# A change to a kernel

A Trainium2 kernel in raw Bass. Each change is traced through the code before it is run; then its result is given, and at the end why.

## The inputs

From the reference program:

~~~python
D_MODEL = 1024
BATCH = 1
SEQ = 512
DEPTH = 2
N_Q_HEADS = 8
N_KV_HEADS = 2
HEAD_DIM = 64
Q_GROUP = N_Q_HEADS // N_KV_HEADS
WINDOW = 128
BLOCK = 128
ROPE_THETA = 500000.0
ROT_DIM = HEAD_DIM // 4
ATTN_WIDTH = N_Q_HEADS * HEAD_DIM
KV_WIDTH = N_KV_HEADS * HEAD_DIM
NEG_INF = -1e30
CONV_WIDTH = D_MODEL // 2
CONV_K = 3
SSM_WIDTH = D_MODEL // 2
SSM_GROUP = 16
SSM_GROUPS = SSM_WIDTH // SSM_GROUP
SSM_STATE = 64
DT_MIN = 1e-3
DT_MAX = 1e-1
N_BRANCH = 3
GATE_WIDTH = N_BRANCH * D_MODEL
FFN_HIDDEN = -(-8 * D_MODEL // (3 * 256)) * 256
NORM_EPS = 1e-6
IN_SIZES = (ATTN_WIDTH, KV_WIDTH, KV_WIDTH, CONV_WIDTH, CONV_WIDTH, CONV_WIDTH, SSM_WIDTH, GATE_WIDTH)
IN_COLS = sum(IN_SIZES)
IN_SPLITS = tuple(int(v) for v in np.cumsum(IN_SIZES)[:-1])
DEPTH_2 = 1
ROPE_THETA_2 = 10000.0
EPS = 1e-6
ATTN_SCALE = HEAD_DIM ** -0.5
Q_BLOCK = 128
DSA_HEADS = 8
DSA_Q_RANK = 256
DSA_KV_RANK = 128
IDX_HEADS = 8
IDX_DIM = 64
DSA_TOPK_MAX = 256
NSA_HEADS = 8
CMP_BLOCK = 32
def setup_inputs(seed=0):
    out = dict(first_inputs(seed))
    for name, value in second_inputs(seed + 1).items():
        if name != "x":
            out[name + "_2"] = value
    return out
def setup_inputs(seed=0):
    import zlib
    import numpy as np
    out = dict(_drawn_inputs(seed))
    spreads = {}
    factors = {'b_gate': 5.421,
     'attn_sinks': 5.668,
     'ssm_a_re': 8.0,
     'ssm_b_re': 3.407,
     'ssm_b_im': 3.439,
     'ssm_c_re': 3.399,
     'ssm_c_im': 3.379,
     'ssm_log_dt': 2.7,
     'norm1_g_2': 3.794,
     'dsa_cq_g_2': 5.085,
     'dsa_ckv_g_2': 8.0,
     'idx_k_ln_g_2': 5.493,
     'idx_k_ln_b_2': 6.147,
     'dsa_qn_g_2': 8.0,
     'dsa_kn_g_2': 8.0,
     'nsa_cmp_pe_2': 8.0,
     'nsa_qn_g_2': 8.0,
     'nsa_kn_g_2': 8.0,
     'norm2_g_2': 8.0,
     'mem_norm_g_2': 8.0,
     'xq_norm_g_2': 8.0,
     'xk_norm_g_2': 8.0,
     'norm3_g_2': 9.64}
    for name, (base, spread) in spreads.items():
        noise = np.random.default_rng([zlib.crc32(name.encode()), seed]).standard_normal(out[name].shape)
        drawn = base * np.exp(spread * noise) if base else spread * noise
        out[name] = __import__('jax').numpy.asarray(drawn.astype(out[name].dtype))
    for name, factor in factors.items():
        out[name] = (out[name] * factor).astype(out[name].dtype)
    return out
~~~

## The kernel

This version passes the check below. Parts that the changes do not touch are left out, as marked.

~~~python
import math
from contextlib import ExitStack
import concourse.bass as bass
import numpy as np
from concourse import mybir
F32 = mybir.dt.float32
F32R = mybir.dt.float32r
ALU = mybir.AluOpType
ACT = mybir.ActivationFunctionType
AX_X = mybir.AxisListType.X
P = 128
SEQ = 512
NB = SEQ // P
D_MODEL = 1024
KD = D_MODEL // P
# ... lines 16 to 20 left out
FFN_CHUNKS = [(0, 8), (8, 8), (16, 6)]
# ... lines 22 to 26 left out
SSM_STATE = 64
# ... lines 28 to 37 left out
MEM = 256
UNITS_SW = 16
XHEADS = 4
# ... lines 41 to 46 stand in the diff
FEATURE_TILES = 4
SSM_FIRST, SSM_LAST = -1, 4 * FEATURE_TILES + 2
def mixer_plan(l):
    first = [("u", l, i) for i in range(4)]
    for i in range(4):
        first += [("q", l, i)] + ([("rot", l, i - 1)] if i else [])
    first += [("k", l, 0), ("rot", l, 3), ("v", l, 0), ("rot", l, 4), ("cc", l, 0), ("vt", l), ("cx", l, 0), ("cb", l, 0)]
# ... lines 54 to 60 stand in the diff
                plan.append(("ssm", t))
                t += 1
# ... lines 63 to 83 left out
def job_plan():
    shape = {"u": (8, "act"), "q": (8, "act"), "k": (8, "act"), "v": (8, "act"), "rot": (0, "dve"), "vt": (0, "act"),
             "cc": (8, "act"), "cx": (8, "dve"), "cb": (8, "dve"), "glu": (4, "act"), "g0": (8, "act"), "g1": (8, "act"),
             "g2": (8, "act"), "ao": (4, "dve"), "co": (4, "dve"), "so": (4, "dve")}
    jobs = []
# ... lines 89 to 99 stand in the diff
    for key in PROJECTIONS:
        K = {"kvd": 1, "kd": 1, "iq": 2, "uq": 2}.get(key[0], 8)
        jobs.append((key, K, SEQ, "act"))
    jobs += [(("out2", i), 8, SEQ, "dve") for i in range(KD)]
# ... lines 104 to 110 stand in the diff
    kind = key[0]
    cols = lambda a, c, n=P: a[:, c:c + n]
    both = lambda a, c0, c1: np.concatenate([a[:, c0:c0 + HEAD], a[:, c1:c1 + HEAD]], 1)
    pairs = lambda a: np.concatenate(
        [np.concatenate([a[j * HEAD:(j + 1) * HEAD], a[(j + 4) * HEAD:(j + 5) * HEAD]]) for j in range(4)])
    if kind in ("u", "k", "v", "cc", "cx", "cb"):
        return cols(w["w_in"][key[1]], W_IN_COLS[kind] + P * key[2])
    if kind in ("g0", "g1", "g2"):
# ... lines 119 to 131 left out
    if kind in ("gt", "up"):
        return cols(w["w_ffn_in"][key[1]], P * key[2] + (FFN_TILES * P if kind == "up" else 0))
    if kind == "fo":
        t0, nt = FFN_CHUNKS[key[2]]
# ... lines 136 to 159 left out
    if kind in ("xk", "xv", "xq", "xo"):
# ... lines 161 to 164 left out
        t0, nt = FF2_CHUNKS[key[1]]
# ... lines 166 to 220 left out
        for ft in range(FEATURE_TILES):
# ... lines 222 to 235 left out
CONST_N = _n
# ... lines 237 to 255 left out
        pos = np.arange(SEQ, dtype=np.float32)
# ... lines 257 to 293 left out
        out.append(dict(kind="slc", b=b, j=j, W=(b + 1) * P, k0=0, first=True, last=False))
        out.append(dict(kind="cmp", b=b, j=j, W=CMP_N, k0=0, first=False, last=False))
        out.append(dict(kind="win", b=b, j=j, W=(b + 1) * P, k0=0, first=False, last=True))
# ... lines 297 to 301 left out
    for kind, make in (("nsa", units_nsa), ("dsa", units_dsa)):
# ... lines 303 to 314 left out
        self.eng, self.chain, self.count = eng, chain, {}
    def done(self, ins, sem=None):
        sem = sem or self.chain
        ins.then_inc(sem, 1)
        self.count[sem.name] = self.count.get(sem.name, 0) + 1
        self.eng.wait_ge(sem, self.count[sem.name])
def block_program(nc, wstream, params, ssmp, cmpw, consts, rope2, xT, memT, outT):
    jobs = job_plan()
    weights = [j for j in jobs if j[1]]
    offset, number, taken = {}, {}, {}
    tile_of = {key: n for n, (key, *_) in enumerate(weights)}
    at = 0
    free_count = {"act": 0, "dve": 0}
    for n, (key, K, N, who) in enumerate(jobs):
# ... lines 329 to 331 left out
        taken[key] = (who, free_count[who])
# ... lines 333 to 336 left out
    with ctx:
        def sem(name):
            return ctx.enter_context(nc.semaphore(name))
        base = (nc.sbuf_base + 63) // 64 * 64
        cursor = [base]
        def place(name, shape, dt, at=None):
            size = 4 * int(np.prod(shape[1:]))
            off = cursor[0] if at is None else at
            if at is None:
                cursor[0] += (size + 31) // 32 * 32
            return nc.alloc_sbuf_tensor_at(name, shape, dt, offset=off), off
        X, _ = place("x", [P, KD, SEQ], F32)
        Hh, _ = place("h_hi", [P, KD, SEQ], F32R)
        Hl, _ = place("h_lo", [P, KD, SEQ], F32R)
        Mh, m_at = place("m_hi", [P, KD, SEQ], F32R)
        Ml, _ = place("m_lo", [P, KD, SEQ], F32R)
        Bh, b_at = place("b_hi", [P, 12, SEQ], F32R)
        Bl, _ = place("b_lo", [P, 12, SEQ], F32R)
        R, _ = place("work_m", [P, 2 * KD * SEQ], F32, at=m_at)
        R2, _ = place("work_b", [P, 24 * SEQ], F32, at=b_at)
        raw, _ = place("w_raw", [P, RAW_SLOTS, 8 * P], F32)
        Wh, _ = place("w_hi", [P, SPLIT_SLOTS, 8, P], F32R)
        Wl, _ = place("w_lo", [P, SPLIT_SLOTS, 8, P], F32R)
        CON, _ = place("consts", [P, CONST_N], F32)
# ... lines 361 to 366 stand in the diff
        gtok, _ = place("gate_tok", [P, NB, 24], F32)
        wtok, _ = place("widx_tok", [P, NB, 8], F32)
        m8, _ = place("max8", [P, 8], F32)
        TS, _ = place("small_work", [P, 4448], F32)
        assert cursor[0] <= nc.sbuf_usable_end, (cursor[0], nc.sbuf_usable_end)
        psG = ctx.enter_context(nc.psum_tensor("psG", [P, GEMM_BANKS, SEQ], F32))
        psS = ctx.enter_context(nc.psum_tensor("psS", [P, 2, SEQ], F32))
        psT = ctx.enter_context(nc.psum_tensor("psT", [P, 2, SEQ], F32))
        psO = ctx.enter_context(nc.psum_tensor("psO", [P, SEQ], F32))
# ... lines 376 to 380 left out
        def par(key, i=0, n=1):
            c, _ = pcol[key]
            return PAR[:, c + i:c + i + n]
        eps, sgn, J = par("eps"), par("sgn"), par("J", 0, 9)
        s_raw = [sem(f"weights_landed{i}") for i in range(RAW_SLOTS)]
        s_hi = sem("weights_hi")
        s_split = sem("weights_split")
        s_job = sem("product_done")
        s_took = {"act": sem("product_taken_act"), "dve": sem("product_taken_dve")}
        s_mats = sem("matrices_landed")
        s_in, s_par, s_ssm0, s_rope2 = (sem(n + "_landed") for n in ("consts", "params", "ssm_eigen", "rope2"))
        s_x = [sem(f"x_landed{i}") for i in range(4)]
        s_mem = sem("memory_landed")
        s_ssmp = [sem("ssm_params_landed0"), sem("ssm_params_landed1")]
        s_toep, s_w2 = sem("toeplitz_landed"), sem("swapped_w_landed")
        s_cw = sem("cmp_weights_landed")
        s_out = sem("out_landed")
        c_act, c_dve, c_pool = sem("act_chain"), sem("dve_chain"), sem("pool_chain")
        s_sqk, s_sqm, s_ms, s_sd = sem("squares"), sem("squares_summed"), sem("mean_square"), sem("norm_root")
        s_dg, s_rr = sem("inverse_root_diagonal"), sem("inverse_root_spread")
        s_xs, s_hh, s_h, s_hp = sem("x_scaled"), sem("h_hi_ready"), sem("h_lo_ready_dve"), sem("h_lo_ready_pool")
        s_m, s_kx, s_kxsq, s_kxms, s_xtr, s_vx = (sem("mem_" + n) for n in (
# ... lines 403 to 408 stand in the diff
        v = {n: sem("ssm_" + n) for n in names}
        s_rawt, s_rot, s_rope = sem("rope_in"), sem("rotated"), sem("roped")
        s_vraw, s_vt, s_vtok = sem("v_raw"), sem("v_transposed"), sem("v_tok")
        s_cc, s_cy = sem("conv_cc"), sem("conv_y")
        s_sig, s_merged = sem("gate_sigmoid"), sem("merged")
        s_silu, s_hid = sem("silu"), sem("hidden")
        s_sc, s_masked, s_neg, s_exp = sem("scores"), sem("masked"), sem("neg_max"), sem("exped")
        s_prob, s_tr, s_pt, s_pv, s_oe = (sem(x) for x in ("probs", "probs_t", "probs_t_sb", "pv", "attn_out"))
        s_is, s_ir, s_ia, s_sel = sem("idx_scores"), sem("idx_relu"), sem("idx_added"), sem("selected")
        s_p = {n: sem("post_" + n) for n in ("raw", "cmpin", "cmpo", "cmean", "cen", "sqa", "sqd", "mean", "sd",
                                          "qn", "rot", "rotd", "out", "tok", "toksb")}
        block = ctx.enter_context(nc.Block())
        def work(t, off, shape):
            n = int(np.prod(shape[1:]))
            a = t[0:shape[0], off:off + n]
            if len(shape) == 3:
                a = a.rearrange("p (a b) -> p a b", b=shape[2])
            elif len(shape) == 4:
                a = a.rearrange("p (a b c) -> p a b c", b=shape[2], c=shape[3])
            return a
        qT1, kT1, vt1 = work(R, 0, [P, 4, SEQ]), work(R, 2048, [P, SEQ]), work(R, 2560, [P, NB, P])
        rotC, rotS = work(R, 3072, [P, SSM_G, SSM_C]), work(R, 3584, [P, SSM_G, SSM_C])
        uT = work(R, 4096, [P, 4, SEQ])
# ... lines 432 to 468 left out
        cmpW = work(R2, 6144, [P, CMP_L, P])
        cmpin = work(TS, 0, [P, CMP_L, CMP_N])
# ... lines 471 to 477 stand in the diff
        xraw = work(R2, 3584, [P, 2, MEM])
        mH = Bh[:, 0:4, :].rearrange("p a b -> p (a b)").rearrange("p (k n) -> p k n", n=MEM)
# ... lines 480 to 506 left out
        def moving(key, k):
# ... lines 508 to 512 left out
            if kind == "co":
# ... lines 514 to 520 stand in the diff
            if kind in ("kd", "kvd"):
                return Bh[:, 10, :], Bl[:, 10, :]
            if kind in ("xk", "xv"):
# ... lines 524 to 530 stand in the diff
        last_product = {"norm2": ("out2",), "norm3": ("xo",)}
# ... lines 532 to 539 stand in the diff
            if u["kind"] == "x":
                return (xs if sign > 0 else xneg)[:, 2 * u["j"]:2 * u["j"] + 2, u["b"]]
# ... lines 542 to 557 left out
        for key in PROJECTIONS + [("xq", j) for j in range(4)]:
# ... lines 559 to 655 left out
        def _(pe):
            def free_bank(key):
                n = number[key]
                if n >= GEMM_BANKS:
# ... lines 660 to 671 stand in the diff
                    whi, wlo = Wh[:, w % SPLIT_SLOTS, k, :], Wl[:, w % SPLIT_SLOTS, k, :]
# ... lines 673 to 683 stand in the diff
                    return [(s_m, k + 1)]
# ... lines 685 to 707 left out
            def square_mean(name):
                pe.wait_ge(s_sqm, (KD - 1) * (NORMS[name] + 1))
                blocks = MEM // P if name == "mem" else NB
                for b in range(blocks):
# ... lines 712 to 722 stand in the diff
                    ins = pe.transpose(psT[0:SSM_C, j // 4, (j % 4) * P:(j % 4 + 1) * P], uT[:, ft, j::SSM_T], ident)
# ... lines 724 to 873 left out
            def phase_of(p, phase):
                kind = p["kind"]
                N = CMP_N if kind == "cmpk" and phase != "cmp" else SEQ
# ... lines 877 to 916 left out
                elif phase == "rot":
# ... lines 918 to 923 left out
                    pe.matmul(psS[:, 1, 0:N], rots[2], rt, start=True, stop=True).then_inc(s_p["rot"], 1)
# ... lines 925 to 936 left out
                    ins.then_inc(s_p["tok"], 1)
# ... lines 938 to 944 stand in the diff
                pe.wait_ge(s_kxsq, j + 1)
# ... lines 946 to 949 left out
            def memory_values_transpose(j):
# ... lines 951 to 953 left out
                for i in range(2):
                    ins = pe.transpose(psT[:, 1, i * P:(i + 1) * P],
                                       xraw[:, j % 2, i * P:(i + 1) * P], ident)
# ... lines 957 to 968 stand in the diff
                        pass
                    elif key[0] == "rot":
# ... lines 971 to 973 left out
                    else:
# ... lines 975 to 985 stand in the diff
                            elif t == t0 + 4:
                                spread_root("mem", MEM)
# ... lines 988 to 994 stand in the diff
            memory_keys_mean(0)
            product(("xk", 2))
# ... lines 997 to 1010 left out
            pe.wait_ge(s_p["toksb"], block2_done["toksb"])
# ... lines 1012 to 1030 stand in the diff
        def _(act):
            line = Line(act, c_act)
# ... lines 1033 to 1039 left out
            def from_bank(key):
                n = number[key]
                act.wait_ge(s_job, tile_of[key] + 1)
                return psG[:, n % GEMM_BANKS, 0:jobs[n][2]]
            def round_weights(n):
                if n >= len(weights):
                    return
                K = weights[n][1]
                act.wait_ge(s_raw[n % RAW_SLOTS], 16 * (n // RAW_SLOTS + 1))
                if n >= SPLIT_SLOTS:
                    act.wait_ge(s_job, n - SPLIT_SLOTS + 1)
                hi = Wh[:, n % SPLIT_SLOTS, 0:K, :].rearrange("p k n -> p (k n)")
                act.activation(hi, raw[:, n % RAW_SLOTS, 0:K * P], ACT.Copy).then_inc(s_hi, 1)
            def round_after(key):
                round_weights(tile_of[key] + SPLIT_SLOTS)
            def square(name, k):
# ... lines 1056 to 1059 left out
                elif name == "mem":
                    act.wait_ge(s_mem, 16)
                    cols = MEM
                elif name == "norm1":
                    act.wait_ge(s_fin, k + 1)
                else:
                    act.wait_ge(s_took["dve"], taken[last_product[name] + (k,)][1])
# ... lines 1067 to 1073 stand in the diff
                act.wait_ge(s_ms, NORMS[name] + 1)
                do(act.activation(root_tok[:, 0:blocks], psS[:, 0, 0:blocks], ACT.Sqrt, bias=eps), s_sd)
            def squares_and_root(name):
# ... lines 1077 to 1091 stand in the diff
                do(act.activation(sm[:, 0], eig[:, 2], ACT.Exp), v["dt"])
            def magnitudes(l):
# ... lines 1094 to 1211 left out
            def phase_of(p, phase):
                kind = p["kind"]
                N = CMP_N if kind == "cmpk" else SEQ
                if phase == "mean":
                    act.wait_ge(s_p["mean"], p["mean"])
# ... lines 1217 to 1219 left out
                    scale = {"lat2": 4.0, "lat1": 8.0}.get(kind, 1.0)
                    do(act.activation(roots[p["sd"] % 2][:, 0:N], psT[:, 1, 0:N], ACT.Sqrt, bias=eps, scale=scale), s_p["sd"])
                elif phase == "query":
                    act.wait_ge(s_p["mean"], p["mean"])
                    if kind == "qrms":
# ... lines 1225 to 1231 stand in the diff
                    if kind == "tok":
                        do(act.activation(p["dest"], t, ACT.Copy), s_p["toksb"])
# ... lines 1234 to 1271 left out
            def unit_step(l, i):
# ... lines 1273 to 1275 left out
                if i + 1 < UNITS_SW:
# ... lines 1277 to 1283 stand in the diff
                    bank = from_bank(key)
                    if r >= 2:
                        act.wait_ge(s_rope, r - 1)
                    do(act.activation(rawt[:, r % 2, :], bank, ACT.Copy, scale=HEAD ** -0.5 if kind == "q" else 1.0),
                       s_took["act"])
                    act.sem_inc(s_rawt, 1)
                elif kind == "v":
                    do(act.activation(tmp[:, 2, :], from_bank(key), ACT.Copy), s_took["act"])
                    act.sem_inc(s_vraw, 1)
                elif kind == "vt":
                    act.wait_ge(s_vt, l + 1)
                    bank = psG[:, number[key] % GEMM_BANKS, :]
                    do(act.activation(vt1[:, :, :].rearrange("p a b -> p (a b)"), bank, ACT.Copy), s_took["act"])
                    act.sem_inc(s_vtok, 1)
                elif kind == "cc":
                    bank = from_bank(key)
                    i = key[2]
                    act.wait_ge(*((s_cy, 4 * l + i) if i else (s_rope, 5 * (l + 1))))
                    do(act.activation(tmp[:, 0, :], bank, ACT.Copy), s_took["act"])
                elif kind == "glu":
                    bank = from_bank(key)
                    i = key[2]
                    act.wait_ge(*((v["glu_out"], 4 * l + i) if i else (s_cy, 4 * (l + 1))))
                    do(act.activation(tmp[:, 0, :], bank, ACT.Sigmoid), s_took["act"])
                elif kind in ("g0", "g1", "g2"):
                    bank = from_bank(key)
                    n = gate_number(key)
                    if n >= 2:
                        act.wait_ge(s_sig, n - 1)
                    do(act.activation(rawt[:, n % 2, :], bank, ACT.Sigmoid, bias=par(("b_gate", l), int(kind[1]) * KD + key[2])),
                       s_took["act"])
# ... lines 1315 to 1326 stand in the diff
                for what, key in mixer_plan(l):
                    if what == "ssm":
                        ssm_step(l, key)
                    elif what == "unit":
# ... lines 1331 to 1340 stand in the diff
                else:
# ... lines 1342 to 1345 left out
                for t in range(FFN_TILES):
# ... lines 1347 to 1356 left out
                    if l + 1 < DEPTH:
                        if t == 2:
                            eigen_exp(l + 1)
                        elif t == 5:
# ... lines 1361 to 1372 stand in the diff
            memory_keys_take(1)
# ... lines 1374 to 1390 left out
            act.dma_start(cmpW.rearrange("p a b -> p (a b)"), cmpw[0]).then_inc(s_cw, 16)
# ... lines 1392 to 1408 stand in the diff
                            round_after(("fo2", c, i))
        @block.vector
        def _(dve):
            line = Line(dve, c_dve)
            do = line.done
            def from_bank(key):
                n = number[key]
                dve.wait_ge(s_job, tile_of[key] + 1)
                return psG[:, n % GEMM_BANKS, 0:jobs[n][2]]
            def tt(out, a, b, op, s=None):
                do(dve.tensor_tensor(out, a, b, op), s)
            def stt(out, a, s_, b, op0, op1, s=None):
                do(dve.scalar_tensor_tensor(out, a, s_, b, op0, op1), s)
# ... lines 1422 to 1424 left out
            def split(hi, lo, src, s):
                do(dve.tensor_copy(hi, src))
                tt(lo, src, hi.bitcast(F32), ALU.subtract, s)
            def add_square(name, k):
# ... lines 1429 to 1435 stand in the diff
                dve.wait_ge(s_sd, NORMS[name] + 1)
                do(dve.reciprocal(r, r))
# ... lines 1438 to 1450 stand in the diff
                    dve.wait_ge(s_hh, KD * base + k + 1)
                    dve.tensor_tensor(Hl[:, k], tmp[:, k % 3, :], Hh[:, k].bitcast(F32), ALU.subtract).then_inc(s_h, 1)
                for k in range(KD):
# ... lines 1454 to 1460 stand in the diff
                dve.wait_ge(s_h, KD // 2 * (base + 1))
                dve.wait_ge(s_hp, KD // 2 * (base + 1))
                dve.wait_ge(s_xs, KD * (base + 1))
# ... lines 1464 to 1469 left out
            def residual(key, i, norm=None):
# ... lines 1471 to 1479 stand in the diff
                ts(red, red, big, None, ALU.subtract)
# ... lines 1481 to 1621 left out
            def prepare(l, part):
                scratch = TO.rearrange("p a b -> p (a b)")
                if part == 0:
                    coefficient_angles(l)
                elif part == 1:
                    coefficient_sine()
                elif part == 2:
                    coefficient_cosine()
                elif part == 3:
                    coefficients(l)
                elif part == 4:
                    build_inputs(l * FEATURE_TILES, scratch)
                elif part == 5:
                    build_outputs(l * FEATURE_TILES, scratch)
                    do(dve.memset(TO, 0.0), v["toep_clear"])
# ... lines 1637 to 1686 left out
            def unit_out(u):
# ... lines 1688 to 1692 left out
                if kind == "x":
# ... lines 1694 to 1701 stand in the diff
                tt(lo[:, t, q], psO[:, 0:P], hi[:, t, q].bitcast(F32), ALU.subtract, s_oe)
            def unit_step(l, i):
# ... lines 1704 to 1706 left out
                if i + 1 < UNITS_SW:
# ... lines 1708 to 1714 stand in the diff
                    dest = qT1[:, i] if i < 4 else kT1
# ... lines 1716 to 1718 left out
                elif kind == "cx":
                    i = key[2]
                    dve.wait_ge(s_took["act"], taken["cc", l, i][1])
# ... lines 1722 to 1786 left out
            def phase_of(p, phase):
                kind = p["kind"]
                N = CMP_N if kind == "cmpk" else SEQ
# ... lines 1790 to 1801 left out
                elif phase == "mean":
                    r = roots[p["sd"] % 2][:, 0:N]
                    dve.wait_ge(s_p["sd"], p["sd"])
# ... lines 1805 to 1816 left out
                elif phase == "query":
# ... lines 1818 to 1825 stand in the diff
                        dve.wait_ge(s_p["rot"], p["rot"])
# ... lines 1827 to 1829 left out
                elif phase == "rot":
# ... lines 1831 to 1834 left out
                    dve.wait_ge(s_p["rot"], p["rot"])
# ... lines 1836 to 1853 left out
            def project(ps):
                for new, old in waves(ps):
# ... lines 1856 to 1859 left out
                    if new and new["kind"] in ("cmpk", "cmpv"):
# ... lines 1861 to 1876 stand in the diff
                    if what == "ssm":
                        ssm_step(l, key)
                    elif what == "unit":
# ... lines 1880 to 1894 stand in the diff
                        elif l == DEPTH - 1 and at == 4:
# ... lines 1896 to 1903 stand in the diff
                        residual(("fo", l, c, i), i, NEXT_NORM[l] if c == len(FFN_CHUNKS) - 1 else None)
# ... lines 1905 to 1910 left out
            dve.wait_ge(s_p["toksb"], block2_done["toksb"])
# ... lines 1912 to 1929 stand in the diff
def cmp_weights(a):
# ... lines 1931 to 1939 left out
    for key, K, _, _ in (job for job in job_plan() if job[1]):
# ... lines 1941 to 1959 left out
~~~

## The check

Each version is built for the chip and then run in the instruction-level simulator with its race detector on. The run must end, and the outputs must be finite and agree with the reference within bounds. A version can fail by a data race, a semaphore race, a deadlock, NaN or inf, wrong values, a read of memory that it has not written, or a refusal by the build. The simulator fills memory that was never written with NaN and refuses most reads of bytes that still belong to an earlier tile. The race detector takes semaphore waits and drains, with what follows from them, as order. Queue order serves between TensorE's matmuls and transposes, except in the row-tile case below; on another engine it does not order a compute instruction's write after an earlier compute instruction's read, whatever the distance. It also counts as data races, when nothing orders them, two engines on one PSUM bank and 32-partition quadrant, reads included; two matmuls from different row tiles of one tiling mode into one bank and quadrant; and two Pool instructions in which different Q7 cores both read or both write the same 16 partitions, the cores being counted from each operand's start partition. A wait on an engine's compute instruction covers its earlier compute instructions. Most reads of SBUF or PSUM bytes last written under another tensor's name are refused, padding included.

## Change 1, to the kernel above

~~~diff
--- before.py
+++ after.py
@@ -41,6 +41,7 @@
 RAW_SLOTS = 3
 SPLIT_SLOTS = 3
 GEMM_BANKS = 3
+UNSCALED = 2
 PROJECTIONS = [("p2", n) for n in ("cq0", "cq1", "ckv", "kc", "ki", "wg", "ks")] + [
     ("kvd",), ("p2", "kw"), ("kd",), ("p2", "vc"), ("iq", 0), ("p2", "vs"), ("iq", 1), ("p2", "vw"), ("iq", 2),
     ("p2", "qn0"), ("iq", 3), ("p2", "qn1"), ("uq", 0), ("p2", "qn2"), ("uq", 1), ("p2", "qn3"), ("uq", 2), ("uq", 3)]
@@ -54,7 +55,7 @@
     for i in range(1, 4):
         first += [("cc", l, i), ("cx", l, i), ("cb", l, i)]
     plan, t, products = [], SSM_FIRST, 0
-    ahead = 3 if l == 0 else 2
+    ahead = 3
     for key in first:
         if key[0] not in ("rot", "vt"):
             if products >= ahead and t <= SSM_LAST:
@@ -89,11 +90,12 @@
     for l in range(DEPTH):
         for what, key in mixer_plan(l):
             if what == "job":
-                jobs.append((key, shape[key[0]][0], SEQ, shape[key[0]][1]))
+                late = key[0] == "u" and key[2] < UNSCALED
+                jobs.append((key, shape[key[0]][0], SEQ, "dve" if late else shape[key[0]][1]))
         jobs += [(("mix", l, i), 8, SEQ, "dve") for i in range(KD)]
         for c, (t0, nt) in enumerate(FFN_CHUNKS):
             for t in range(t0, t0 + nt):
-                jobs += [(("gt", l, t), 8, SEQ, "act"), (("up", l, t), 8, SEQ, "dve")]
+                jobs += [(("gt", l, t), 8, SEQ, "dve"), (("up", l, t), 8, SEQ, "dve")]
             jobs += [(("fo", l, c, i), nt, SEQ, "dve") for i in range(KD)]
     jobs += [(("xk", i), 8, MEM, "act") for i in range(XHEADS)]
     jobs += [(("xv", i), 8, MEM, "act") for i in range(XHEADS)]
@@ -104,7 +106,7 @@
     jobs += [(("xq", i), 8, SEQ, "act") for i in range(XHEADS)]
     jobs += [(("xo", i), 4, SEQ, "dve") for i in range(KD)]
     for c, (t0, nt) in enumerate(FF2_CHUNKS):
-        jobs += [(("fi", t), 8, SEQ, "act") for t in range(t0, t0 + nt)]
+        jobs += [(("fi", t), 8, SEQ, "dve") for t in range(t0, t0 + nt)]
         jobs += [(("fo2", c, i), nt, SEQ, "dve") for i in range(KD)]
     return jobs
 def weight_tile(w, key):
@@ -361,6 +363,7 @@
         PAR, _ = place("params", [P, npar], F32)
         sqr, _ = place("squares", [P, 2, SEQ], F32)
         root_tok, _ = place("norm_root_tok", [P, NB], F32)
+        root_sq, _ = place("norm_root_tok_sq", [P, NB], F32)
         tmp, _ = place("tmp", [P, 3, SEQ], F32)
         rawt, _ = place("raw_tile", [P, 2, SEQ], F32)
         stat, _ = place("stats", [P, 4, 12], F32)
@@ -403,6 +406,8 @@
             "h_ready", "keys_raw", "keys_squared", "keys_mean", "values_transposed", "values_ready"))
         s_xtr_in = sem("mem_values_raw")
         s_kxsd, s_kxn, s_norm = sem("mem_keys_root"), sem("mem_keys_ready"), sem("prob_factor")
+        s_gh, s_gl, s_read = sem("raw_h_hi_ready"), sem("raw_h_lo_ready"), sem("raw_h_read")
+        s_rs, s_xms, s_hsq = sem("inverse_root_copied"), sem("query_mean_scaled"), sem("hidden_hi_ready")
         s_y, s_fin = sem("final_x_ready"), sem("final_norm")
         names = ("dt args coef wb w1 g_out g_sb wbt wt_sb u2 u2_sb ug ug_sb e z yc yc_sb yt ypre ys "
                  "ysplit glu_out toep_clear").split()
@@ -471,7 +476,7 @@
         cmpt = work(TS, 1000, [P, 2, CMP_N])
         cqf = work(TS, 0, [P, 3, SEQ])
         raws = [rawt[:, 0, :], rawt[:, 1, :], work(R2, 11 * SEQ, [P, SEQ]), work(R2, 23 * SEQ, [P, SEQ])]
-        qx, kx, vx = work(R, 0, [P, 4, SEQ]), work(TS, 1100, [P, XHEADS, MEM]), work(TS, 2124, [P, 2, XHEADS * P])
+        qx, kx, vx = work(R2, 0, [P, 4, SEQ]), work(TS, 1100, [P, XHEADS, MEM]), work(TS, 2124, [P, 2, XHEADS * P])
         memf = work(R2, 8192, [P, KD, MEM])
         xsq = work(R2, 2048, [P, 2, MEM])
         xsd = work(R2, 2560, [P, XHEADS, MEM])
@@ -514,7 +519,7 @@
                 return Bh[:, 4 + k, :], Bl[:, 4 + k, :]
             if kind == "so":
                 return Bh[:, 8 + k, :], Bl[:, 8 + k, :]
-            if kind in ("mix", "fo", "fo2"):
+            if kind in ("mix", "fo", "fo2", "xq", "xo"):
                 return Mh[:, k, :], Ml[:, k, :]
             if kind in ("iq", "uq"):
                 return Bh[:, 8 + k, :], Bl[:, 8 + k, :]
@@ -524,7 +529,11 @@
                 return mH[:, k, :], mL[:, k, :]
             return Hh[:, k, :], Hl[:, k, :]
         NORMS = {"mix0": 0, "ffn0": 1, "mix1": 2, "ffn1": 3, "mem": 4, "final": 5, "norm1": 6, "norm2": 7, "norm3": 8}
-        h_norm = {name: i for i, name in enumerate(n for n in NORMS if n not in ("final", "mem"))}
+        SPREAD = {name: i for i, name in enumerate(n for n in NORMS if n != "norm2")}
+        h_norm = {name: i for i, name in enumerate(("mix0", "mix1", "norm1"))}
+        late = {"mix0": ("norm_mix", 0), "ffn0": ("norm_ffn", 0), "mix1": ("norm_mix", 1), "ffn1": ("norm_ffn", 1),
+                "norm2": "norm2", "norm3": "norm3"}
+        late_no = {name: i for i, name in enumerate(late)}
         first_job = {"mix0": ("u", 0, 0), "ffn0": ("gt", 0, 0), "mix1": ("u", 1, 0), "ffn1": ("gt", 1, 0),
                      "norm1": PROJECTIONS[0], "norm2": ("xq", 0), "norm3": ("fi", 0)}
         NEXT_NORM = [f"mix{l}" for l in range(1, DEPTH)] + ["final"]
@@ -532,8 +541,15 @@
         for l in range(DEPTH):
             last_product[f"ffn{l}"] = ("mix", l)
             last_product[NEXT_NORM[l]] = ("fo", l, len(FFN_CHUNKS) - 1)
-        norm_before = {tile_of[key] + SPLIT_SLOTS: name for name, key in first_job.items()}
+        norm_before = {tile_of[first_job[name]] + SPLIT_SLOTS + (name in late): name for name in h_norm}
+        def raw_parts(name):
+            return (Mh, Ml) if name == "norm2" else (Hh, Hl)
         roots = (sqr[:, 0, :], sqr[:, 1, :])
+        rinv = sqr[:, 0, :]
+        def square_tile(name, k):
+            if name == "mem":
+                return tmp[:, 0, (k % 2) * MEM:(k % 2 + 1) * MEM]
+            return sqr[:, k % 2, :]
         qs, qneg = (work(TS, 3200 + 64 * i, [P, 8, NB, 2]) for i in range(2))
         xs, xneg = (work(TS, 3328 + 16 * i, [P, XHEADS, NB]) for i in range(2))
         def query_factors(u, sign=1):
@@ -660,12 +676,14 @@
                     who, count = taken[jobs[n - GEMM_BANKS][0]]
                     pe.wait_ge(s_took[who], count)
                 return psG[:, n % GEMM_BANKS, 0:jobs[n][2]]
-            def product(key):
+            def product(key, between=None, reads=None):
                 w = tile_of[key]
                 K = weights[w][1]
                 pe.wait_ge(s_split, w + 1)
                 out = free_bank(key)
                 for k in range(K):
+                    if between and k in between:
+                        square_mean(between[k])
                     hi, lo = moving(key, k)
                     for need in h_need(key, k):
                         pe.wait_ge(*need)
@@ -673,11 +691,15 @@
                     pe.matmul(out, whi, hi, start=(k == 0), stop=False)
                     pe.matmul(out, whi, lo, start=False, stop=False)
                     ins = pe.matmul(out, wlo, hi, start=False, stop=(k == K - 1))
+                    if reads and k < K - 1:
+                        ins.then_inc(s_read, 1)
                 ins.then_inc(s_job, 1)
             def h_need(key, k):
                 kind = key[0]
                 for name, first in first_job.items():
-                    if key == first:
+                    if key == first and name in late:
+                        return [(s_gl, KD * late_no[name] + k + 1)]
+                    if key == (first if name not in late else ("u", first[1], UNSCALED)) and name in h_norm:
                         n_ = KD // 2 * h_norm[name] + k // 2 + 1
                         return [(s_hp if k % 2 else s_h, n_)]
                 if kind == "xk" and key[1] == 0:
@@ -712,11 +734,12 @@
                     ins = pe.matmul(psS[:, 0, b:b + 1], tmp[:, 2, b * P:(b + 1) * P], ones[:, 0:1], start=True, stop=True)
                 ins.then_inc(s_ms, 1)
             def spread_root(name, cols=SEQ):
-                pe.wait_ge(s_dg, NORMS[name] + 1)
+                pe.wait_ge(s_dg, SPREAD[name] + 1)
                 pe.matmul(psO[:, 0:cols], ones, tmp[:, 0, 0:cols], start=True, stop=True).then_inc(s_rr, 1)
             def positions_to_partitions(f):
                 l, ft = divmod(f, FEATURE_TILES)
-                pe.wait_ge(s_took["act"], taken["u", l, ft][1])
+                who, count = taken["u", l, ft]
+                pe.wait_ge(s_took[who], count)
                 if f:
                     pe.wait_ge(v["wt_sb"], f)
                 for j in range(SSM_T):
@@ -938,7 +961,7 @@
             def project(ps):
                 for new, old in waves(ps):
                     if new:
-                        product(new["key"])
+                        product(new["key"], between={5: "norm2"} if new["key"] == ("xq", 0) else None)
                     for p, phase in old:
                         phase_of(p, phase)
             def memory_keys_mean(j):
@@ -957,12 +980,14 @@
                 ins.then_inc(s_xtr, 1)
             pe.wait_ge(s_mats, 16)
             for l in range(DEPTH):
-                if l == 0:
-                    square_mean("mix0")
-                spread_root(f"mix{l}")
                 for what, key in mixer_plan(l):
                     if what == "ssm":
                         ssm_step(l, key)
+                    elif key == ("u", l, 0):
+                        product(key, between={5: f"mix{l}"})
+                        spread_root(f"mix{l}")
+                    elif key == ("u", l, UNSCALED - 1):
+                        product(key, reads=True)
                     elif what == "unit":
                         unit_step(l, key)
                     elif what == "scale":
@@ -975,11 +1000,11 @@
                         product(key)
                 for i in range(KD):
                     product(("mix", l, i))
-                square_mean(f"ffn{l}")
-                spread_root(f"ffn{l}")
                 for c, (t0, nt) in enumerate(FFN_CHUNKS):
                     for t in range(t0, t0 + nt):
-                        product(("gt", l, t))
+                        product(("gt", l, t), between={5: f"ffn{l}"} if t == 0 else None)
+                        if t == 0:
+                            spread_root(f"ffn{l}")
                         if l == DEPTH - 1 and c == 1 and t < t0 + 5:
                             if t == t0 + 3:
                                 square_mean("mem")
@@ -988,7 +1013,7 @@
                         product(("up", l, t))
                     for i in range(KD):
                         product(("fo", l, c, i))
-                square_mean(NEXT_NORM[l])
+            square_mean("final")
             product(("xk", 0))
             spread_root("final")
             product(("xk", 1))
@@ -1012,19 +1037,17 @@
             attention(units2, lambda i, w: indexer_head(*beside(i, w)) if beside(i, w) and beside(i, w)[1] < 8 else None)
             for i in range(KD):
                 product(("out2", i))
-            square_mean("norm2")
-            spread_root("norm2")
             project(x_posts)
             pe.wait_ge(s_p["out"], all_done["out"])
             pe.wait_ge(s_kxn, XHEADS)
             attention(units["x"])
             for i in range(KD):
                 product(("xo", i))
-            square_mean("norm3")
-            spread_root("norm3")
             for c, (t0, nt) in enumerate(FF2_CHUNKS):
                 for t in range(t0, t0 + nt):
-                    product(("fi", t))
+                    product(("fi", t), between={5: "norm3"} if t == 0 else None)
+                    if t == 0:
+                        spread_root("norm3")
                 for i in range(KD):
                     product(("fo2", c, i))
         @block.scalar
@@ -1067,7 +1090,7 @@
                 if k >= 3:
                     act.wait_ge(s_sqm, (KD - 1) * NORMS[name] + k - 2)
                 src = memf[:, k] if name == "mem" else X[:, k]
-                dest = sqr[:, k % 2, 0:cols] if k else tmp[:, 2, 0:cols]
+                dest = square_tile(name, k) if k else tmp[:, 2, 0:cols]
                 do(act.activation(dest, src, ACT.Square), s_sqk)
             def root(name):
                 blocks = MEM // P if name == "mem" else NB
@@ -1077,15 +1100,32 @@
                 do(act.activation(stat[:, 3, 11:12], eps, ACT.Sqrt))
                 for k in range(KD):
                     square(name, k)
+                    if name in late:
+                        hi, _ = raw_parts(name)
+                        act.activation(hi[:, k], X[:, k], ACT.Copy, scale=par(late[name], k)).then_inc(s_gh, 1)
                     if name in last_product and k + 1 < KD:
                         round_after(last_product[name] + (k,))
+                if name == "mix0":
+                    for n in range(SPLIT_SLOTS):
+                        round_weights(n)
+                elif name in late:
+                    round_after(last_product[name] + (KD - 1,))
                 root(name)
-                if name in last_product:
+                if name == "final":
                     round_after(last_product[name] + (KD - 1,))
+                if name in late and name != "norm2":
+                    round_after(first_job[name])
+                    act.wait_ge(s_rr, SPREAD[name] + 1)
+                    act.activation(rinv, psO[:, :], ACT.Copy).then_inc(s_rs, 1)
             def high_parts(name):
                 for k in range(KD):
                     n = KD * h_norm[name] + k + 1
                     act.wait_ge(s_xs, n)
+                    if name in late:
+                        if k + 1 < KD:
+                            act.wait_ge(s_read, (KD - 1) * h_norm[name] + k + 1)
+                        else:
+                            act.wait_ge(s_job, tile_of["u", first_job[name][1], UNSCALED - 1] + 1)
                     act.activation(Hh[:, k], tmp[:, k % 3, :], ACT.Copy).then_inc(s_hh, 1)
             def eigen_exp(l):
                 act.wait_ge(s_ssm0, 16 * (l + 1))
@@ -1225,7 +1265,8 @@
                         src = psT[:, 1, 0:2 * NB].rearrange("p (b h) -> p b h", h=2)
                         do(act.activation(qs[:, p["tile"]], src, ACT.Sqrt, bias=eps), s_p["sd"])
                     else:
-                        do(act.activation(xs[:, p["tile"]], psT[:, 1, 0:NB], ACT.Sqrt, bias=eps, scale=8.0), s_p["sd"])
+                        act.wait_ge(s_xms, p["tile"] + 1)
+                        do(act.activation(xs[:, p["tile"]], xs[:, p["tile"]], ACT.Sqrt, bias=eps, scale=8.0), s_p["sd"])
                 elif phase == "tok":
                     act.wait_ge(s_p["tok"], p["tok"])
                     t = psS[:, 0, :].rearrange("p (b c) -> p b c", c=P)
@@ -1277,7 +1318,9 @@
                     unit_exp(us[i + 1])
             def take_mixer(key):
                 kind, l = key[0], key[1]
-                if kind == "u":
+                if kind == "u" and key[2] < UNSCALED:
+                    pass
+                elif kind == "u":
                     do(act.activation(uT[:, key[2]], from_bank(key), ACT.Copy), s_took["act"])
                 elif kind in ("q", "k"):
                     r = l * 5 + (key[2] if kind == "q" else 4)
@@ -1315,12 +1358,7 @@
             eigen_exp(0)
             magnitudes(0)
             for l in range(DEPTH):
-                if l == 0:
-                    squares_and_root(f"mix{l}")
-                    for n in range(SPLIT_SLOTS):
-                        round_weights(n)
-                else:
-                    squares_and_root(f"mix{l}")
+                squares_and_root(f"mix{l}")
                 high_parts(f"mix{l}")
                 if l == 0:
                     sines(0)
@@ -1331,10 +1369,9 @@
                         unit_step(l, key)
                     elif what == "job":
                         take_mixer(key)
-                        if key in tile_of:
+                        if key in tile_of and key != ("u", l, 0):
                             round_after(key)
                 squares_and_root(f"ffn{l}")
-                high_parts(f"ffn{l}")
                 if l == DEPTH - 1:
                     act.dma_start(memf, memT).then_inc(s_mem, 16)
                     act.dma_start(CON[:, CONST_AT["C1"]:CONST_AT["C1"] + 2 * SEQ], rope2).then_inc(s_rope2, 16)
@@ -1361,12 +1398,11 @@
                             magnitudes(l + 1)
                         elif t == 13:
                             sines(l + 1)
-                    bank = from_bank(("gt", l, t))
                     n = FFN_TILES * l + t
-                    if n >= 2:
-                        act.wait_ge(s_hid, n - 1)
-                    do(act.activation(rawt[:, n % 2, :], bank, ACT.Silu), s_took["act"])
-                    round_after(("gt", l, t))
+                    act.wait_ge(s_took["dve"], taken["gt", l, t][1])
+                    do(act.activation(rawt[:, n % 2, :], rawt[:, n % 2, :], ACT.Silu), s_silu)
+                    if t:
+                        round_after(("gt", l, t))
                     round_after(("up", l, t))
             squares_and_root("final")
             memory_keys_take(0)
@@ -1392,17 +1428,16 @@
             project(block2_posts)
             attention(units2, lambda i, w: indexer_head(*beside(i, w)) if beside(i, w) and beside(i, w)[1] < 8 else None)
             squares_and_root("norm2")
-            high_parts("norm2")
             project(x_posts)
             attention(units["x"])
             squares_and_root("norm3")
-            high_parts("norm3")
             for t in range(32):
-                bank = from_bank(("fi", t))
                 n = FFN_TILES * DEPTH + t
-                act.wait_ge(s_hid, n - 1)
-                do(act.activation(rawt[:, n % 2, :], bank, ACT.Relu), s_took["act"])
-                round_after(("fi", t))
+                act.wait_ge(s_took["dve"], taken["fi", t][1])
+                do(act.activation(rawt[:, n % 2, :], rawt[:, n % 2, :], ACT.Square))
+                do(act.activation(Mh[:, t % 8], rawt[:, n % 2, :], ACT.Copy), s_hsq)
+                if t:
+                    round_after(("fi", t))
                 for c, (t0, nt) in enumerate(FF2_CHUNKS):
                     if t == t0 + nt - 1:
                         for i in range(KD):
@@ -1429,7 +1464,7 @@
                 if k:
                     n = MEM if name == "mem" else SEQ
                     dve.wait_ge(s_sqk, KD * NORMS[name] + k + 1)
-                    tt(tmp[:, 2, 0:n], tmp[:, 2, 0:n], sqr[:, k % 2, 0:n], ALU.add, s_sqm)
+                    tt(tmp[:, 2, 0:n], tmp[:, 2, 0:n], square_tile(name, k), ALU.add, s_sqm)
             def inverse_root(name):
                 blocks = MEM // P if name == "mem" else NB
                 r = root_tok[:, 0:blocks]
@@ -1438,13 +1473,16 @@
                 ts(r, r, float(D_MODEL), None, ALU.mult)
                 tt(tmp[:, 0, 0:blocks * P].rearrange("p (b c) -> p b c", c=P), ident.unsqueeze(1).to_broadcast([P, blocks, P]),
                    r.unsqueeze(2).to_broadcast([P, blocks, P]), ALU.mult, s_dg)
-                dve.wait_ge(s_rr, NORMS[name] + 1)
+                dve.wait_ge(s_rr, SPREAD[name] + 1)
+            def low_raw(name, k):
+                hi, lo = raw_parts(name)
+                dve.wait_ge(s_gh, KD * late_no[name] + k + 1)
+                stt(lo[:, k], X[:, k], par(late[name], k), hi[:, k].bitcast(F32), ALU.mult, ALU.subtract, s_gl)
             def normalise(name, gain):
                 inverse_root(name)
-                rinv = psO
                 if name == "final":
                     for k in range(KD):
-                        dve.scalar_tensor_tensor(X[:, k], X[:, k], par(gain, k), rinv[:, :], ALU.mult, ALU.mult).then_inc(s_fin, 1)
+                        dve.scalar_tensor_tensor(X[:, k], X[:, k], par(gain, k), psO[:, :], ALU.mult, ALU.mult).then_inc(s_fin, 1)
                     return
                 base = h_norm[name]
                 def low_part(k):
@@ -1454,7 +1492,7 @@
                     if k >= 3:
                         dve.wait_ge(*((s_h, KD // 2 * base + (k - 3) // 2 + 1) if k % 2 else
                                       (s_hp, KD // 2 * base + (k - 3) // 2 + 1)))
-                    dve.scalar_tensor_tensor(tmp[:, k % 3, :], X[:, k], par(gain, k), rinv[:, :],
+                    dve.scalar_tensor_tensor(tmp[:, k % 3, :], X[:, k], par(gain, k), psO[:, :],
                                              ALU.mult, ALU.mult).then_inc(s_xs, 1)
                     if k % 2:
                         low_part(k - 1)
@@ -1471,9 +1509,13 @@
                 bank = from_bank(key)
                 tt(X[:, i], X[:, i], bank, ALU.add, s_took["dve"])
                 if norm and i:
+                    if norm in late:
+                        low_raw(norm, i - 1)
                     add_square(norm, i - 1)
                 if norm and i == KD - 1:
                     add_square(norm, i)
+                    if norm in late:
+                        low_raw(norm, i)
             def reduce_angle(a):
                 big = 1.5 * 2.0 ** 23
                 ts(red, a, 1.0 / (2 * math.pi), big, ALU.mult, ALU.add)
@@ -1694,8 +1736,8 @@
                     for a in range(2):
                         o = psO[:, a * P:(a + 1) * P]
                         t = 2 * j + a
-                        do(dve.tensor_copy(Hh[:, t, q], o))
-                        tt(Hl[:, t, q], o, Hh[:, t, q].bitcast(F32), ALU.subtract, s_oe if a else None)
+                        do(dve.tensor_copy(Mh[:, t, q], o))
+                        tt(Ml[:, t, q], o, Mh[:, t, q].bitcast(F32), ALU.subtract, s_oe if a else None)
                     return
                 hi, lo, t = {"sw": (Bh, Bl, j), "dsa": (Hh, Hl, j)}.get(kind, (Hh, Hl, 4 + j))
                 do(dve.tensor_copy(hi[:, t, q], psO[:, 0:P]))
@@ -1708,7 +1750,10 @@
                     unit_max(us[i + 1])
             def take_mixer(key):
                 kind, l = key[0], key[1]
-                if kind == "rot":
+                if kind == "u" and key[2] < UNSCALED:
+                    dve.wait_ge(s_rs, late_no[f"mix{l}"] + 1)
+                    tt(uT[:, key[2]], from_bank(key), rinv, ALU.mult, s_took["dve"])
+                elif kind == "rot":
                     i = key[2]
                     r = l * 5 + i
                     dve.wait_ge(s_rot, r + 1)
@@ -1818,8 +1863,13 @@
                     C, S = tabs
                     pos, neg, scale = ((qs[:, p["tile"]], qneg[:, p["tile"]], HEAD ** -0.5) if kind == "qrms" else
                                        (xs[:, p["tile"]], xneg[:, p["tile"]], P ** -0.5))
+                    if kind == "xqrms":
+                        dve.wait_ge(s_p["mean"], p["mean"])
+                        tt(pos, psT[:, 1, 0:NB], root_sq[:, :], ALU.mult, s_xms)
                     dve.wait_ge(s_p["sd"], p["sd"])
                     do(dve.reciprocal(pos, pos))
+                    if kind == "xqrms":
+                        tt(pos, pos, root_tok[:, :], ALU.mult)
                     ts(neg, pos, -scale, None, ALU.mult)
                     ts(pos, pos, scale, None, ALU.mult, None, None if kind == "qrms" else s_p["out"])
                     if kind == "qrms":
@@ -1861,16 +1911,20 @@
                         windows(new)
             dve.wait_ge(s_par, 16)
             dve.wait_ge(s_ssm0, 16)
-            for part in range(2):
-                prepare(0, part)
+            prepare(0, 0)
             for k in range(KD):
                 add_square("mix0", k)
+                low_raw("mix0", k)
+            for part in range(1, 3):
+                prepare(0, part)
             dve.wait_ge(s_mats, 16)
             for l in range(DEPTH):
                 normalise(f"mix{l}", ("norm_mix", l))
+                for i in range(UNSCALED):
+                    take_mixer(("u", l, i))
                 if l == 0:
                     dve.wait_ge(s_in, 16)
-                    for part in range(2, 6):
+                    for part in range(3, 6):
                         prepare(0, part)
                 do(dve.memset(zc[:, 0:2], 0.0))
                 for what, key in mixer_plan(l):
@@ -1880,15 +1934,17 @@
                         unit_step(l, key)
                     elif what == "scale":
                         unit_scale(units[f"sw{l}"][key])
-                    else:
+                    elif key[0] != "u":
                         take_mixer(key)
                 for i in range(KD):
                     residual(("mix", l, i), i, f"ffn{l}")
-                normalise(f"ffn{l}", ("norm_ffn", l))
+                inverse_root(f"ffn{l}")
+                dve.wait_ge(s_rs, late_no[f"ffn{l}"] + 1)
                 for c, (t0, nt) in enumerate(FFN_CHUNKS):
                     for t in range(t0, t0 + nt):
                         n = FFN_TILES * l + t
                         at = t - FFN_CHUNKS[1][0]
+                        tt(rawt[:, n % 2, :], from_bank(("gt", l, t)), rinv, ALU.mult, s_took["dve"])
                         if l == DEPTH - 1 and 0 <= at < 4:
                             add_square("mem", 2 * at)
                             add_square("mem", 2 * at + 1)
@@ -1896,8 +1952,9 @@
                             memory_normalise()
                         if l + 1 < DEPTH and t in (3, 6, 9, 14, 16, 18):
                             prepare(l + 1, (3, 6, 9, 14, 16, 18).index(t))
+                        dve.wait_ge(s_silu, n + 1)
+                        tt(rawt[:, n % 2, :], rawt[:, n % 2, :], rinv, ALU.mult)
                         bank = from_bank(("up", l, t))
-                        dve.wait_ge(s_took["act"], taken["gt", l, t][1])
                         tt(tmp[:, 1, :], bank, rawt[:, n % 2, :], ALU.mult, s_took["dve"])
                         split(Mh[:, t - t0], Ml[:, t - t0], tmp[:, 1, :], s_hid)
                     for i in range(KD):
@@ -1912,18 +1969,21 @@
             attention(units2, lambda i, w: indexer_step(*beside(i, w)) if beside(i, w) else None)
             for i in range(KD):
                 residual(("out2", i), i, "norm2")
-            normalise("norm2", "norm2")
+            dve.wait_ge(s_sd, NORMS["norm2"] + 1)
+            do(dve.reciprocal(root_tok[:, :], root_tok[:, :]))
+            tt(root_sq[:, :], root_tok[:, :], root_tok[:, :], ALU.mult)
             project(x_posts)
             attention(units["x"])
             for i in range(KD):
                 residual(("xo", i), i, "norm3")
-            normalise("norm3", "norm3")
+            inverse_root("norm3")
+            dve.wait_ge(s_rs, late_no["norm3"])
             for c, (t0, nt) in enumerate(FF2_CHUNKS):
                 for t in range(t0, t0 + nt):
                     n = FFN_TILES * DEPTH + t
-                    dve.wait_ge(s_took["act"], taken["fi", t][1])
-                    tt(tmp[:, 1, :], rawt[:, n % 2, :], rawt[:, n % 2, :], ALU.mult)
-                    split(Mh[:, t - t0], Ml[:, t - t0], tmp[:, 1, :], s_hid)
+                    stt(rawt[:, n % 2, :], from_bank(("fi", t)), 0.0, rinv, ALU.max, ALU.mult, s_took["dve"])
+                    dve.wait_ge(s_hsq, t + 1)
+                    tt(Ml[:, t - t0], rawt[:, n % 2, :], Mh[:, t - t0].bitcast(F32), ALU.subtract, s_hid)
                 for i in range(KD):
                     residual(("fo2", c, i), i)
             dve.sem_inc(s_y, 1)
~~~

### Trace

1. Hunks, in order.
- `UNSCALED = 2`; `ahead` becomes 3 for both layers.
- Jobs u0, u1, gt and fi are now taken by "dve".
- `root_sq` is placed in SBUF, 16 bytes per partition.
- New semaphores: s_gh, s_gl, s_read, s_rs, s_xms, s_hsq.
- `qx` moves to R2. The xq and xo products read Mh/Ml.
- New or redefined tables: SPREAD, h_norm, late, late_no. `rinv = sqr[:, 0, :]`. Mem squares go to tmp[:, 0].
- PE: `between`/`reads` in `product`, square_mean inside a product, spread_root after it.
- ACT: raw high parts, a copy of psO into rinv, in-place Silu, Square plus rounded copy for fi.
- DVE: low_raw, scaled take of u0/u1, ffn and fi scaling, the norm2 root folded into the xq factors, unit_out to Mh/Ml. Layer 0 preparation parts are reordered.

2. Counts of the tables. SPREAD is mix0 0, ffn0 1, mix1 2, ffn1 3, mem 4, final 5, norm1 6, norm3 7. Norm2 has no spread_root and no diagonal, so s_dg and s_rr skip it. late_no is mix0 0, ffn0 1, mix1 2, ffn1 3, norm2 4, norm3 5. s_rs is incremented for all late names but norm2, which gives 5 increments. `dve.wait_ge(s_rs, late_no["norm3"])` asks for 5, the fifth one. The number looks one short, yet it is exact.

3. Can the start deadlock? ACT does the mix0 squares and raw high parts, rounds tiles 0 to 2, then `root` waits s_ms. PE runs u0: at k=5 square_mean waits s_sqm 7, which DVE supplies after eight squares, with no need of u0. ACT then sets s_sd, and `round_after(first_job[name])` needs s_job 1. PE finishes u0 with k=5..7, whose s_gl comes from low_raw on DVE before normalise. PE then waits s_dg, DVE supplies it after s_sd, and s_rr becomes 1. No cycle shows here.

4. Does moving part 2 before normalise wait on `sines(0)`, which ACT runs after high_parts? The body of coefficient_cosine is left out. Layer 1 runs part 2 at t=9 and ACT's sines at t=13, with part 3 at t=14. Part 2 therefore does not need the sines, and the new place is consistent.

5. Overwriting Hh while u1 reads it. ACT writes Hh[:, k] with the scaled parts after `act.wait_ge(s_read, 7 * h_norm + k + 1)`. For mix0, k=0 needs 1, k=6 needs 7, and k=7 waits s_job for u1. s_read is posted by the last matmul of each k of u1 below K - 1, and u0 was earlier on PE. Layer 1 has h_norm 1: k=0 needs 8, the first of its own increments. The Hl writes follow s_hh, hence the same reads. This holds.

6. Who reads psO after spread_root("mix0")? The new ACT lines are:
`act.wait_ge(s_rr, SPREAD[name] + 1)` and `act.activation(rinv, psO[:, :], ACT.Copy).then_inc(s_rs, 1)`.
DVE in `normalise("mix0")` calls inverse_root, whose last line is `dve.wait_ge(s_rr, SPREAD[name] + 1)`, and goes on to the loop. At k=0 there is no wait, since the guard is `if k >= 3`. It issues `dve.scalar_tensor_tensor(tmp[:, 0, :], X[:, 0], par(gain, 0), psO[:, :], ...)`. Both engines wait only for s_rr 1, and both then read all 128 partitions of the single psO bank.

7. Does anything order the two reads? In the direction copy before DVE, s_rs is needed. DVE waits for it only in `take_mixer(("u", l, i))`, called after normalise has returned. The s_hh wait in low_part(0) comes after the k=1 read has been issued, so k=0 and k=1 have no such cover. In the direction DVE before copy, ACT waits for s_xs only in high_parts, after the copy. Before the copy it holds s_sd, its rounding waits and s_rr, and none of those waits for the DVE read. No path joins them. The lines between `def low_part` and the k=0 read are all printed, with no wait hidden there.

8. Is read against read a fault? The Trainium skill's PSUM page states that two different engines on one bank and quadrant raise a collision, ScalarE read with VectorE read included, and that hardware does not arbitrate. The check counts reads too. In the passing version only DVE read psO after the spread, so the pair is new.

9. The other late norms. For ffn and norm3, DVE waits s_rs before it takes gt or fi and reads rinv from sqr, not psO, so only ACT reads psO there. mix1 repeats the pair of step 6, since normalise runs again with s_rr 3.

10. rinv lifetime. In ffn1 the mem squares go to tmp[:, 0], whose diagonal PE has read before s_rr. sqr is next written for "final" at k=1 and k=2, after `last_product` fo waits on DVE. That leaves rinv intact through the loop.

11. The gt loop. DVE writes rawt[n%2]; ACT waits on the take and applies Silu in place; DVE waits s_silu n+1, multiplies by rinv, then by the raw up bank. This gives silu(g·r)·u·r, the right algebra. Slot n%2 was last read by DVE itself, with the chain wait after it. ACT writes nothing in it before the next take.

12. The fi loop. max(x,0)·r is squared on ACT in place, rounded into Mh[:, t % 8], and DVE subtracts after s_hsq t+1. Whether t % 8 equals t - t0 depends on FF2_CHUNKS, which is left out. Reuse of Mh across chunks is guarded by the take of fi, whose bank follows the fo2 products on PE.

13. Weighing. The tables, the read guards and the start order hold in the printed lines. The psO pair in mix0 is met on every schedule by a detector that goes by semaphore order, and it comes near the start, before any value could be compared. The forecast is a data race: ACT's copy of psO into rinv against DVE's first `scalar_tensor_tensor` reads of the same PSUM bank.

Verdict before the run: it fails with a data race (chance of passing: 4 in 100).

### Result

The version failed with a data race.

~~~text
PsumBankConflict: PSUM bank conflict (core 0): Activation READ(psO) and the earlier DVE READ(psO) both use PSUM bank 7, partitions 0-31, and nothing orders them: the earlier instruction is DVE instruction #56 and engine Activation is only synchronized with DVE instructions through #54.
Prior Instruction I-18892 : DVE TensorScalarPtr out=[dt.float32@tmp_66_set+512:[[1536, 128], [1, 512]]] in=[dt.float32@x_49_set+512:[[4096, 128], [1, 512]], dt.float32@params_62_set+1:[[256, 128], [1, 1]], dt.float32@psO_set:[[512, 128], [1, 512]]] op0=AluOpType.mult reverse0=False op1=AluOpType.mult reverse1=False apply_transpose=False is_tensor_scalar_addr=False is_scalar_tensor_tensor=True is_tensor_tensor_scan=False negate_second_output=False  update:S[x_scaled]++1
Current Instruction I-14741 : ACT Activation wait:S[inverse_root_spread]>=1 out=[dt.float32@squares_63_set:[[1024, 128], [1, 512]]] in=[dt.float32@psO_set:[[512, 128], [1, 512]], 0, 1, 0] func=ActivationFunctionType.Copy  update:S[inverse_root_copied]++1
~~~

## Trying a fix

Steps 6 and 7 found this fault, and step 9 its repeat in mix1. DVE #56 reads `x+512` and writes `tmp+512`, so it is the k=1 multiply. ACT's copy waits only `inverse_root_spread>=1`, covers DVE through #54 and bumps `inverse_root_copied`, which DVE must await first.

~~~diff
--- before.py
+++ after.py
@@ -1481,4 +1481,6 @@
             def normalise(name, gain):
                 inverse_root(name)
+                if name in late:
+                    dve.wait_ge(s_rs, late_no[name] + 1)
                 if name == "final":
                     for k in range(KD):
~~~

The wait asks for 1 in mix0 and 3 in mix1, the counts of their own copies, so both pairs are ordered. ACT's copy needs s_rr, the s_job of u0 and landed weights, none of which waits for the DVE multiplies, so no cycle arises. PE's later psO writes follow the copy through DVE. The remaining risk is a second fault in left-out lines, such as Pool's counts or FF2_CHUNKS, since the run stopped early. Chance of passing: 77 in 100.

The patched version passed the check.

The run bears out the missing order in mix0 and met no further fault, mix1 included; the patched version was not run on a chip. The wait cures the fault: DVE's reads of psO now come after ACT's copy. "DVE must await first" is too strong: the copy could instead stand after high_parts, whose s_xs waits cover all eight reads. That Pool's counts and later psO writers fit, and that the landing of the weights does not wait for the DVE multiplies, was partly a guess at left-out lines.

## Why change 1 failed

The deciding rule is that two engines on one PSUM bank and quadrant conflict unless ordered, reads included; the check and the PSUM skill page both state it. Before the change ACT never read this spread result, so DVE was its sole reader. On a chip harm comes when the reads overlap: the page reports PSUM_COLLISION, status 1004 and wrong data even for ScalarE and VectorE reads. This kernel on a chip: not run.

The trace in hindsight. Steps 6 and 7 decided it, and step 8 supplied the rule. Step 4 inferred the need of part 2 from layer 1's order, its body being left out, and step 12 left `t % 8` against `t - t0` open because FF2_CHUNKS is not printed. The patched version keeps both places, so the check found no fault in them, nor in the start order and guards of steps 3 and 5. Step 9's mix1 repetition has the same repair through late_no 2; its failure was not seen by itself, as the first run stopped at mix0.

To carry over. When a change gives a second engine a copy of a PSUM result, check that each read of that bank and quadrant by another engine is ordered against the copy, in either direction; a shared wait on the producing matmul orders neither read against the other.
